# A change to a kernel

A Trainium2 kernel in raw Bass. Each change is traced through the code before it is run; then its result is given, and at the end why.

## The inputs

From the reference program:

~~~python
D_MODEL = 2048
BATCH = 1
SEQ = 512
DEPTH = 1
DEC_BATCH = 8
DEC_SEQ = 1
PAST_LEN = 4096
PAGE_SIZE = 128
EPS = 1e-6
NEG_INF = -1e30
MIX_WIDTH = D_MODEL
A_GROUPS = 4
A_DIM = 128
A_WIDTH = A_GROUPS * A_DIM
CHUNK = 128
B_HEADS = 16
B_KV_HEADS = 2
B_HEAD_DIM = 64
GQA = B_HEADS // B_KV_HEADS
B_WIDTH = B_HEADS * B_HEAD_DIM
B_KV_WIDTH = B_KV_HEADS * B_HEAD_DIM
WINDOW = 128
N_BUCKETS = 32
MAX_DISTANCE = 128
C_HEADS = 4
C_QK_DIM = 64
C_V_DIM = 128
C_QK_WIDTH = C_HEADS * C_QK_DIM
C_WIDTH = C_HEADS * C_V_DIM
MLSTM_CHUNK = 64
IN_SPLITS = (A_WIDTH, A_WIDTH, B_WIDTH, B_KV_WIDTH, B_KV_WIDTH,
             C_QK_WIDTH, C_QK_WIDTH, C_WIDTH, C_WIDTH, C_HEADS, C_HEADS)
IN_WIDTH = sum(IN_SPLITS)
IN_OFFSETS = tuple(int(o) for o in np.cumsum(IN_SPLITS)[:-1])
D_FF = 5632
CONV_W = 3
kernel_name = "hybrid_sgu_swa_mlstm_convffn_step"
~~~

The reference program's inputs, by name, type and shape:

~~~text
x_prompt: float32 [1, 512, 2048]
x_sample: float32 [8, 1, 2048]
cache_swa_k: float32 [1, 8, 128, 2, 64]
cache_swa_v: float32 [1, 8, 128, 2, 64]
state_mlstm_C: float32 [1, 8, 4, 64, 128]
state_mlstm_n: float32 [1, 8, 4, 64]
state_mlstm_m: float32 [1, 8, 4]
state_ffn_conv: float32 [1, 8, 2, 11264]
rel_bias: float32 [32, 16]
norm1: float32 [1, 2048]
w_in: float32 [1, 2048, 3848]
a_v_gain: float32 [1, 512]
a_spatial_w: float32 [1, 4, 128, 128]
a_spatial_b: float32 [1, 4, 128]
b_q_gain: float32 [1, 64]
b_k_gain: float32 [1, 64]
b_sinks: float32 [1, 16]
c_gate_bias: float32 [1, 8]
c_h_gain: float32 [1, 512]
w_out: float32 [1, 2048, 2048]
norm2: float32 [1, 2048]
w_up: float32 [1, 2048, 11264]
ffn_conv_w: float32 [1, 3, 11264]
ffn_conv_b: float32 [1, 11264]
w_down: float32 [1, 5632, 2048]
~~~

## The kernel

This version passes the check below. Parts that the changes do not touch are left out, as marked.

~~~python
from contextlib import ExitStack
import numpy as np
import concourse.bass as bass
from concourse import mybir
F32 = mybir.dt.float32
F32R = mybir.dt.float32r
ACT = mybir.ActivationFunctionType
ALU = mybir.AluOpType
AX_X = mybir.AxisListType.X
P = 128
D = 2048
KC = D // P
T = 512
S = 8
N = T + S
NH = N // 2
NB = T // P
EPS = 1e-6
NEG = -1e30
IN_W = 3848
FF = 5632
F2 = 2 * FF
FC = FF // P
GC = 4
NG = FC // GC
WINDOW = 128
NBUCKET = 32
Z_CQ, Z_CK, Z_CV, Z_CO, Z_AV, Z_BK, Z_BV, Z_BQ, Z_AU, Z_N = 0, 2, 4, 8, 12, 16, 17, 18, 26, 30
COL_C, COL_AV, COL_BK, COL_BQ, COL_AU, COL_G = 2304, 512, 2048, 1024, 0, 3840
SLICE0 = 11
K_ORDER = [4 * c + k for k in range(4) for c in range(4)]
MIX_TILES = [Z_AU + i for i in range(4)] + [Z_BQ + i for i in range(8)] + [Z_CO + i for i in range(4)]
U_OUT = Z_N
U_FFN = U_OUT + KC
U_GRP = 2 * GC
U_ALL = U_FFN + NG * (U_GRP + GC)
def bucket_of(dist):
    n = max(dist, 0)
    if n < NBUCKET // 2:
        return n
    large = NBUCKET // 2 + int(np.float32(np.log(np.float32(n) / np.float32(16))) / np.log(8.0) * 16)
    return min(large, NBUCKET - 1)
def bucket_table():
    e = np.zeros((NBUCKET + 1, 384), np.float32)
    for w in range(384):
        dist = 255 - w
        e[bucket_of(dist) if 0 <= dist < WINDOW else NBUCKET, w] = 1.0
    return e
def hybrid_layer(nc, io):
# ... lines 50 to 53 left out
        def __init__(self, start, size):
            self.start, self.end, self.at = start, start + size, start
        def again(self):
            return Region(self.start, self.end - self.start)
        def take(self, name, shape, dt=F32):
            size = int(np.prod(shape[1:])) * 4
            size = (size + 31) // 32 * 32
            assert self.at + size <= self.end, (name, self.at + size - self.end)
            t = nc.alloc_sbuf_tensor_at(name, shape, dt, offset=self.at)
            self.at += size
            return t
    ACTB = 2 * KC * N * 4
    XB = KC * N * 4
# ... lines 67 to 101 left out
    zT = z1.take("zT", [P, Z_N, N])
# ... lines 103 to 107 left out
    ps = ctx.enter_context(nc.psum_tensor("ps", [P, 8, 512], F32))
    spill = nc.dram_tensor("x_spill", [P, KC * N], F32, kind="Internal").ap()
    BIAS_PITCH = (P + 1) * 384
    bias_rows = nc.dram_tensor("bias_rows", [16, P + 1, 384], F32, kind="Internal").ap()
    def sem(name):
        return ctx.enter_context(nc.semaphore(name))
    out_done = sem("out_done")
    stores = [0]
    def stored():
        stores[0] += 16
        return 16
# ... lines 119 to 135 left out
    def qslot(t, k):
        return t[:, k, :, :]
    def rawq(k, s):
        return raw[:, s, :].rearrange("p (c k n) -> p c k n", c=4, k=4)[:, :, k, :]
    def pair(b):
        return ps[:, b:b + 2, 0:NH]
    def halves(ap):
        return ap.rearrange("p (h n) -> p h n", h=2)
    w_in, w_out, w_up, w_down = io["w_in"], io["w_out"], io["w_up"], io["w_down"]
    def cols_of(w, col):
        return w[:, bass.ds(col, P)].rearrange("(c p) n -> p c n", p=P)
    def down_of(row, m):
        return w_down[bass.ds(row, GC * P), 512 * m:512 * m + 512].rearrange("(c p) n -> p c n", p=P)
    def unit_dst(u, down):
        if down:
            return raw[:, u, :].rearrange("p (c n) -> p c n", c=GC)
        return raw[:, u, :].rearrange("p (c n) -> p c n", c=KC)
# ... lines 153 to 231 left out
    def s(name):
        if name not in sems:
            sems[name] = sem(name)
        return sems[name]
# ... lines 236 to 240 left out
    DIAG = [0, 512, 896, 1152]
    SCORE_AT = [(5, 0), (6, 0), (7, 0), (6, 384)]
    USED_IN = 4 + 4 * Z_N
    USED_OUT = 4 + 4 * U_FFN
    class Chain:
        def __init__(self, eng, semaphore):
            self.eng, self.sem, self.n = eng, semaphore, 0
        def __call__(self, ins):
            self.n += 1
            ins.then_inc(self.sem, 1)
            self.eng.wait_ge(self.sem, self.n)
    out_count = [0]
    def store(eng, dst, src):
        out_count[0] += 16
        eng.dma_start(dst, src).then_inc(out_done, 16)
    def barrier(eng, k):
        eng.drain().then_inc(stage, 1)
        eng.wait_ge(stage, 4 * k)
    def begun(eng):
        eng.sem_inc(begins)
    def heads_of(ap, q):
        return ap.rearrange("p (k q b) -> p q k b", q=2, b=S)[:, q]
    LAST_SLICE = 29
    NORM_SLICES = {24: (0, 1), 25: (2, 3), 26: (4, 5), 27: (6,), 28: (7, 8)}
    def b_tile(k):
        return (Z_BQ + k - 1, GBQ) if k else (Z_BK, GBK)
    def squares_act(act, g):
        for k in NORM_SLICES.get(g, ()):
            act.wait_ge(z_free, b_tile(k)[0] + 3)
            if k >= 2:
                act.wait_ge(s("norm_var"), k - 1)
            nc.scalar.activation(nsq[:, k % 2, :], zT[:, b_tile(k)[0], 0:T], ACT.Square).then_inc(s("norm_sq"), 1)
    def roots_act(act, g):
        for k in NORM_SLICES.get(g, ()):
            act.wait_ge(s("norm_var"), k + 1)
            nc.scalar.activation(nvar[:, k % 2, :], nvar[:, k % 2, :], ACT.Sqrt).then_inc(s("norm_root"), 1)
    def norms_pe(pe, g):
        for k in NORM_SLICES[g]:
            pe.wait_ge(s("norm_sq"), k + 1)
            mm = nc.tensor.matmul(ps[:, 6 + k % 2, :], pairones[:], nsq[:, k % 2, :], start=True, stop=True)
        return mm
# ... lines 282 to 296 left out
    def _(pe):
        def unit_mm(q0, bank, before=None):
            for k in range(4):
                pe.wait_ge(w_lo, q0 + (k + 1))
                if before is not None:
                    before(k)
                tile_mm(k, bank, whi, wlo)
        def tile_mm(k, bank, w_h, w_l, x_h=None, x_l=None):
            x_h, x_l = x_h or act_hi, x_l or act_lo
            for kind, (w, x) in enumerate(((w_h, x_h), (w_h, x_l), (w_l, x_h))):
                for c in range(4):
                    for h in range(2):
                        mm = nc.tensor.matmul(ps[:, bank + h, 0:NH], w[:, k, c, :],
                                              x[:, 4 * c + k, h * NH:(h + 1) * NH],
                                              start=(k == 0 and kind == 0 and c == 0),
                                              stop=(k == 3 and kind == 2 and c == 3))
            mm.then_inc(w_used, 1)
# ... lines 314 to 351 left out
        def keys_and_values(g):
            for i in range(2):
                h = 2 * (g - SLICE0) + i
                for j in range(NB):
                    nc.tensor.transpose(ps[:, 4 + i, j * P:(j + 1) * P], zT[:, Z_CV + h, j * P:(j + 1) * P], ident[:])
            for j in range(NB):
                t = nc.tensor.transpose(ps[:, 6, j * P:(j + 1) * P], zT[:, Z_CK + g - SLICE0, j * P:(j + 1) * P], ident[:])
            if g > SLICE0:
                for h in range(4):
                    t = nc.tensor.transpose(ps[0:S, 7, h * P:(h + 1) * P], zT[:, Z_CV + h, T:N], ident[:])
                return t
            pe.wait_ge(s("c_rows"), 1)
# ... lines 364 to 369 left out
                                     gs[:].rearrange("p a b -> p (a b)"), start=True, stop=True)
            for h in range(4):
                t = nc.tensor.matmul(ps[:, 7, 128 + S * h:128 + S * (h + 1)], sel[:, h, :], gi[:, 7, T:N],
                                     start=True, stop=True)
            return t
        def scores(h):
            r, t2 = 64 * (h % 2), h // 2
            nc.tensor.matmul(ps[:, 4, :], sel[:, h, :], gi[:, 6, 0:T], start=True, stop=True)
            for j in range(NB):
                b, at = SCORE_AT[j]
                mm = nc.tensor.matmul(ps[:, b, at:at + T - j * P], zT[r:r + 64, Z_CK + t2, j * P:(j + 1) * P],
                                      zT[r:r + 64, Z_CQ + t2, j * P:T], start=True, stop=True)
            return mm
        def outputs(h):
            for j in range(NB):
                p_j = pmat[:, DIAG[j]:DIAG[j] + T - j * P]
                nc.tensor.matmul(ps[:, 5, j * P:T], vtok[:, j, h, 0:P], p_j, start=(j == 0), stop=(j == NB - 1))
                nc.tensor.matmul(ps[:, 6, j * P:T], ones[:], p_j, start=(j == 0), stop=(j == NB - 1))
            mm = nc.tensor.matmul(ps[:, 4, :], sel[:, h, :], gi[:, 7, 0:T], start=True, stop=True)
            if h == 0:
                for hp in range(2):
                    mm = nc.tensor.transpose(ps[0:S, 7, hp * P:(hp + 1) * P], kws[:, hp, :], ident[:])
            if h == 1:
                for hh in range(4):
                    r = 64 * (hh % 2)
                    for j in range(NB):
                        mm = nc.tensor.matmul(ps[r:r + 64, 7, 129 * (hh // 2):129 * (hh // 2) + 129], kw[:, j, hh, :],
                                              vtok[:, j, hh, :], start=(j == 0), stop=(j == NB - 1))
            return mm
        def outer(hp):
            pe.wait_ge(s("c_vm"), 2 * hp + 2)
            for q in range(2):
                for half in range(2):
                    mm = nc.tensor.matmul(ps[64 * q:64 * q + 64, 4 + half, :], k8[:, hp * P + 64 * q:hp * P + 64 * q + 64],
                                          vm[:, q, half * 512:half * 512 + 512], start=True, stop=True)
            return mm
        def memory_out():
            for h in range(4):
                r = 64 * (h % 2)
                for b in range(S):
                    nc.tensor.matmul(ps[:, 4 + h % 2, S * h + b:S * h + b + 1], cst[r:r + 64, 2 * b + h // 2, :],
                                     zT[r:r + 64, Z_CQ + h // 2, T + b:T + b + 1], start=True, stop=True)
                mm = nc.tensor.matmul(ps[:, 4 + h % 2, 64 + S * h:64 + S * (h + 1)], ones[r:r + 64, :],
                                      nq[r:r + 64, h // 2, :], start=True, stop=True)
            return mm
        def late(g):
            if g == 21:
                for b, squares in ((4, nsq), (5, nsqa)):
                    pe.wait_ge(s("row_sq"), b - 3)
                    for c in range(4):
                        mm = nc.tensor.matmul(ps[0:4, b, :], band[:, 3 - c:7 - c], squares[:, c, :],
                                              start=(c == 0), stop=(c == 3))
                pe.wait_ge(s("ws_in"), 16)
                for c in range(4):
                    mm = nc.tensor.transpose(ps[:, 6, c * P:(c + 1) * P], ws[:, c, :], ident[:])
            if g in (22, 23):
                for c in range(4):
                    mm = nc.tensor.matmul(ps[:, 4 + c, :], sel[:, c, :], head_rows[:, g - 22, :], start=True, stop=True)
            if g in (24, 25):
                outer(g - 24)
            if g == 26:
                memory_out()
            if g in (27, 28):
                for i in range(2):
                    for j in range(NB):
                        nc.tensor.transpose(ps[:, 4 + i, j * P:(j + 1) * P],
                                            zT[:, Z_AV + 2 * (g - 27) + i, j * P:(j + 1) * P], ident[:])
            if g in NORM_SLICES:
                mm = norms_pe(pe, g)
            if g == 27:
                pe.wait_ge(s("dec_sq"), 1)
                nc.tensor.matmul(ps[:, 7, 0:8 * S], ones[:], dsq[:, 0:8, :], start=True, stop=True)
                mm = nc.tensor.matmul(ps[:, 7, 8 * S:18 * S], pairones[:], dsq[:, 8:18, :], start=True, stop=True)
            if g == 29:
                pe.wait_ge(s("a_wst"), 1)
                for c in range(4):
                    for j in range(NB):
                        mm = nc.tensor.matmul(ps[:, 4 + c, j * P:(j + 1) * P], vnt[:, j, c, :], wst[:, c, :],
                                              start=True, stop=True)
            return mm
        def slice_pe(g):
            if g > SLICE0:
                pe.wait_ge(slice_read, g - SLICE0)
            if g < SLICE0 + 2:
                mm = keys_and_values(g)
            elif g < SLICE0 + 10:
                h = (g - SLICE0 - 2) // 2
                mm = outputs(h) if (g - SLICE0) % 2 else scores(h)
            else:
                mm = late(g)
            mm.then_inc(slice_mm, 1)
        def new_keys():
            pe.wait_ge(slice_read, Z_N - 1 - SLICE0)
            pe.wait_ge(z_free, Z_N + 1)
            nc.tensor.transpose(ps[:, 0, 0:P], zT[:, Z_BK, T - P:T], ident[:])
            nc.tensor.transpose(ps[0:S, 0, 128:256], zT[:, Z_BK, T:N], ident[:])
            nc.tensor.transpose(ps[0:S, 0, 256:384], zT[:, Z_BV, T:N], ident[:]).then_inc(s("b_t"), 1)
            for j in range(NB):
                t = nc.tensor.transpose(ps[:, 1, j * P:(j + 1) * P], zT[:, Z_BV, j * P:(j + 1) * P], ident[:])
            t.then_inc(s("b_t"), 1)
        slice_pe(SLICE0)
        for u in range(SLICE0 + 1, Z_N):
            pe.wait_ge(z_free, u + 1)
            unit_mm(4 * u, 2 * (u % 2))
            if u == Z_N - 1:
                new_keys()
            slice_pe(u)
        pe.wait_ge(z_free, Z_N + 2)
        pe.wait_ge(s("kc_in"), 16 * 4)
        for b in range(S):
            t = nc.tensor.transpose(ps[:, 2 + b // 4, (b % 4) * P:(b % 4 + 1) * P], kc_[:, b, :], ident[:])
        t.then_inc(s("b_kct"), 1)
        pe.wait_ge(s("b_kct_read"), 2)
        pe.wait_ge(s("b_q8"), 1)
        for b in range(S):
            mm = nc.tensor.matmul(ps[:, 2, b * 16:b * 16 + 16], kct[:, b, :], qb_[:, b, :], start=True, stop=True)
        mm.then_inc(s("b_s8"), 1)
        pe.wait_ge(slice_read, LAST_SLICE - SLICE0 + 1)
        for c in range(4):
            t = nc.tensor.transpose(ps[0:S, 5, c * P:(c + 1) * P], zT[:, Z_AV + c, T:N], ident[:])
        t.then_inc(s("a_v8"), 1)
        pe.wait_ge(s("b_s8_read"), 1)
        nc.tensor.transpose(ps[:, 3, 0:P], s_t[:], ident[:]).then_inc(s("b_s8t"), 1)
        pe.wait_ge(s("b_p8"), 1)
        nc.tensor.transpose(ps[:, 2, 0:P], s_s[:, 0:P], ident[:]).then_inc(s("b_p8t"), 1)
        pe.wait_ge(s("b_p8t_read"), 1)
        for b in range(S):
            mm = nc.tensor.matmul(ps[:, 3, b * 16:b * 16 + 16], vc_[:, b, :], p_t[:, b * 16:b * 16 + 16],
                                  start=True, stop=True)
        mm.then_inc(s("b_o8"), 1)
        pe.wait_ge(s("b_vk"), 1)
        with pe.Fori(0, 2) as it:
            first = it * 16
            def qk(n):
                kv, sl, i = n // 8, n // 4 % 2, n % 4
                pe.wait_ge(s("b_pair"), it * 4 + (n // 4 + 1))
                pe.wait_ge(s("b_sc_free"), first + (n + 1))
                for r in range(2):
                    lo = 0 if i else P
                    mm = nc.tensor.matmul(ps[:, 4 - 2 * r + n % 2, lo:256],
                                          qst[64 * r:64 * r + 64, sl, i * P:(i + 1) * P],
                                          kd[64 * r:64 * r + 64, kv, (i - 1) * P + lo:(i + 1) * P],
                                          start=True, stop=True)
                mm.then_inc(s("b_qk"), 1)
            def turn(n):
                i = n % 4
                pe.wait_ge(s("b_prob"), first + (n + 1))
                pe.wait_ge(s("b_pt"), first + (n + 1))
                for r in range(2):
                    for kb in range(0 if i else 1, 2):
                        t = nc.tensor.transpose(ps[:, 6, (2 * r + kb) * P:(2 * r + kb + 1) * P],
                                                sx[:, n % 4, r, kb * P:(kb + 1) * P], ident[:])
                t.then_inc(s("b_turn"), 1)
            def pv(n):
                kv, i = n // 8, n % 4
                pe.wait_ge(s("b_pt"), first + (n + 2))
                pe.wait_ge(s("b_o_free"), first + (n + 1))
                for r in range(2):
                    for kb in range(0 if i else 1, 2):
                        mm = nc.tensor.matmul(ps[64 * r:64 * r + 64, 7 * (n % 2), 0:P],
                                              vtb[:, i - 1 + kb, 64 * kv:64 * kv + 64],
                                              pt[:, n % 2, (2 * r + kb) * P:(2 * r + kb + 1) * P],
                                              start=(kb == 0 or i == 0), stop=(kb == 1))
                mm.then_inc(s("b_o"), 1)
            for n in range(16 + 3):
                if n < 16:
                    qk(n)
                if 2 <= n < 18:
                    turn(n - 2)
                if n >= 3:
                    pv(n - 3)
        pe.wait_ge(s("b_ended"), 2)
        barrier(pe, 1)
        for u in range(2):
            pe.wait_ge(z_free, U_OUT + u + 1)
            unit_mm(4 * (U_OUT + u), 2 * u,
                    before=(lambda k: pe.wait_ge(mix_lo, 4 * (k + 1))) if u == 0 else None)
        with pe.Fori(U_OUT // 2 + 1, U_FFN // 2) as i:
            for u in range(2):
                pe.wait_ge(z_free, i * 2 + (u + 1))
                unit_mm(i * 8 + 4 * u, 2 * u)
        def up_mm(q0, bank, before=None):
            for k in range(4):
                pe.wait_ge(w_lo, q0 + (k + 1))
                if before is not None:
                    before(k)
                tile_mm(k, bank, whi, wlo, h2_hi, h2_lo)
        def down_mm(q0, d0):
            for k in range(4):
                pe.wait_ge(w_lo, q0 + (k + 1))
                pe.wait_ge(s("d_add"), d0 + (k + 1))
                b = 4 + 2 * (k % 2)
                for kind, (w, x) in enumerate(((whi, g_hi), (whi, g_lo), (wlo, g_hi))):
                    for c in range(4):
                        for h in range(2):
                            mm = nc.tensor.matmul(ps[:, b + h, 0:NH], w[:, k, c, :], x[:, c, h * NH:(h + 1) * NH],
                                                  start=(kind == 0 and c == 0), stop=(kind == 2 and c == 3))
                mm.then_inc(w_used, 1)
                yield k
        def first_up(k):
            pe.wait_ge(s("h2_lo"), 13 + k)
        def sum_squares():
            pe.wait_ge(s("o_sum"), KC)
            for h in range(2):
                mm = nc.tensor.matmul(ps[:, 4 + h, 0:NH], ones[:], ssum[:, h * NH:(h + 1) * NH], start=True, stop=True)
            mm.then_inc(s("o_sum_mm"), 1)
        def turn_params(grp, d0):
            pe.wait_ge(s("par_in"), grp * 48 + 48)
            if d0 is not None:
                pe.wait_ge(s("d_add"), d0 + 2)
                begun(pe)
            for c in range(2 * GC):
                t = nc.tensor.transpose(ps[:, 6, 20 * c:20 * c + 20], par_rows[:, c // GC, (c % GC) * P:(c % GC + 1) * P],
                                        ident[0:20, 0:20])
            t.then_inc(s("par_turn"), 1)
        def up_units(q0, use0, j, before=None, params=None):
            for u in range(2):
                pe.wait_ge(z_free, use0 + (2 * j + u + 1))
                up_mm(q0 + 4 * u, 2 * u, before if u == 0 else None)
                if before is not None and u == 0:
                    sum_squares()
                if params is not None and u == (0 if before is None else 1):
                    turn_params(*params)
        up_units(4 * U_FFN, U_FFN, 0, first_up, (0, None))
        for j in range(1, GC):
            up_units(4 * U_FFN + 8 * j, U_FFN, j)
        with pe.Fori(1, NG) as i:
            q0, use0 = i * 48 + 4 * (U_FFN + U_GRP - 12), i * 8 + U_FFN
            up_units(q0, use0, 0, None, (i, i * 16 - 16))
            pe.wait_ge(s("par_ready"), i + 1)
            pe.wait_ge(s("g_lo"), i * GC)
            for m in range(GC):
                for _ in down_mm(q0 + (8 + 4 * m), i * 16 + (4 * m - 16)):
                    pass
            for j in range(1, GC):
                up_units(q0 + (16 + 8 * j), use0, j)
        def turn_tail(r):
            b = 2 + r % 2
            if r >= 2:
                pe.wait_ge(s("t_read"), r - 1)
            for c in range(4):
                t = nc.tensor.transpose(ps[0:S + 2, b, c * P:(c + 1) * P], ztail[:, 4 * r + c, :], ident[:])
            t.then_inc(s("t_turn"), 1)
        def turn_y(dt):
            pe.wait_ge(s("d_add"), (NG - 1) * 16 + dt + 3)
            if dt >= 2:
                pe.wait_ge(s("y_read"), dt - 1)
            for j in range(NB):
                t = nc.tensor.transpose(ps[:, dt % 2, j * P:(j + 1) * P], xT[:, dt, j * P:(j + 1) * P], ident[:])
            t.then_inc(s("y_turn"), 1)
        pe.wait_ge(z_free, U_FFN + 8 * NG + 2)
        tails = iter(range(FC // 2))
        for _ in range(6):
            turn_tail(next(tails))
        pe.wait_ge(s("g_lo"), NG * GC)
        for m in range(GC):
            for k in down_mm(4 * (U_ALL - GC + m), (NG - 1) * 16 + 4 * m):
                if 4 * m + k >= 1:
                    turn_y(4 * m + k - 1)
                    turn_tail(next(tails))
        turn_y(15)
        turn_tail(next(tails))
        assert next(tails, None) is None
        pe.wait_ge(s("t_read"), FC // 2)
        for q in range(4):
            if q == 0:
                pe.wait_ge(s("d_add"), NG * 16 + 2)
            for c in range(4):
                t = nc.tensor.transpose(ps[0:S, 4 + q, c * P:(c + 1) * P], xT[:, 4 * q + c, T:N], ident[:])
        t.then_inc(s("y8_turn"), 1)
    @block.scalar
    def _(act):
        link = Chain(act, chain_a)
        def q_hi(q, k, slot, landed):
            if k == 0:
                act.wait_ge(raw_in[slot], landed)
            act.wait_ge(w_used, q + 1)
            nc.scalar.activation(whi[:, k, :, :], rawq(k, slot), ACT.Copy)\
                .then_inc(w_hi, 1)
        def unit_hi(q0, slot, landed):
            for k in range(4):
                q_hi(q0 + k, k, slot, landed)
        for rows, name, a, b in (((0, 16), "norm1", 0, D), ((16, 32), "norm2", 0, D),
                                 ((32, 36), "a_v_gain", 0, 512), ((36, 40), "c_h_gain", 0, 512)):
            act.dma_start(vrow[rows[0]:rows[1], :], io[name].rearrange("l (c p) -> (l c) p", p=P)).then_inc(vec_in, 16)
        for row, name in ((40, "b_q_gain"), (41, "b_k_gain")):
            for h in range(2):
                act.dma_start(vrow[row:row + 1, 64 * h:64 * h + 64], io[name]).then_inc(vec_in, 16)
        for idx in range(0, 16, 2):
            i, c4 = idx // 4, idx % 4
            act.wait_ge(x_tr, idx + 1)
# ... lines 661 to 670 left out
        for c in K_ORDER:
            nc.scalar.activation(act_hi[:, c, :], xT[:, c, :], ACT.Copy, scale=vecs[:, G1 + c:G1 + c + 1]).then_inc(h_hi, 1)
        def hi_pairs(first, last):
            with act.Fori(first, last) as i:
                unit_hi(i * 8 + 4, 1, i * 16 + 16)
                unit_hi(i * 8 + 8, 0, i * 16 + 32)
# ... lines 677 to 700 left out
        def values(g):
            for i in range(2):
                nc.scalar.activation(vtok[:, :, 2 * (g - SLICE0) + i, 0:P], ps[:, 4 + i, :].rearrange("p (j n) -> p j n", j=NB),
                                     ACT.Copy).then_inc(s("c_v_read"), 1)
                yield
            if g > SLICE0:
                nc.scalar.activation(v8[:], ps[0:S, 7, :], ACT.Copy).then_inc(s("c_v_read"), 1)
        def decays(h):
            act.wait_ge(s("c_masked"), h + 1)
            for j in range(NB):
                b_j = ct[:, j, h:h + 1]
                last = nc.scalar.activation(dmat[:, DIAG[j]:DIAG[j] + P], tmpm[:, j * P:(j + 1) * P], ACT.Exp, bias=b_j)
                if j < NB - 1:
                    last = nc.scalar.activation(dmat[:, DIAG[j] + P:DIAG[j] + T - j * P], ps[:, 4, (j + 1) * P:T],
                                                ACT.Exp, bias=b_j)
            last.then_inc(s("c_decay"), 1)
            yield
        def outputs(h):
            nc.scalar.activation(qab[:], ps[:, 6, :], ACT.Abs).then_inc(s("c_abs"), 1)
            yield
            if h == 1:
                act.wait_ge(s("c_mem_read"), 1)
                for q in range(2):
                    store(act, io["C_prompt"].rearrange("l b (k two) d e -> two d (l b k) e", two=2)[q],
                          cout[64 * q:64 * q + 64, :, 0:P])
                    store(act, io["n_prompt"].rearrange("l b (k two) d -> two d (l b k)", two=2)[q],
                          cout[64 * q:64 * q + 64, :, P])
        def after_heads():
            act.wait_ge(z_free, Z_AV + 4 + 2)
            link(nc.scalar.activation(zT[:, Z_AV:Z_AV + 4, :], zT[:, Z_AV:Z_AV + 4, :], ACT.Gelu))
            yield
            act.wait_ge(s("c_head"), 4)
            for q in range(2):
                act.dma_start(cst[64 * q:64 * q + 64, :, :],
                              io["state_mlstm_C"].rearrange("l b (k two) d e -> two d (l b k) e", two=2)[q])\
                    .then_inc(s("c_in"), 16)
            nc.scalar.activation(nsq[:], zT[:, Z_CV:Z_CV + 4, 0:T], ACT.Square).then_inc(s("row_sq"), 1)
            yield
            nc.scalar.activation(nsqa[:], zT[:, Z_AV:Z_AV + 4, 0:T], ACT.Square).then_inc(s("row_sq"), 1)
        def late(g):
# ... lines 741 to 745 left out
            if g == 22:
                act.dma_start(kc_[1:P, :, :], io["cache_swa_k"][0, :, 1:P].rearrange("b w h d -> w b (h d)")).then_inc(s("kc_in"), 16)
                nc.scalar.activation(zT[:, Z_CO:Z_CO + 4, :], zT[:, Z_CO:Z_CO + 4, :], ACT.Sigmoid).then_inc(s("c_sig"), 1)
                yield
            if g == 24:
# ... lines 751 to 771 left out
            if g == 26:
                act.wait_ge(s("c_num8_read"), 1)
                act.wait_ge(z_free, Z_BQ + 8 + 2)
                nc.scalar.activation(dsq[:, 0:4, :], zT[:, Z_CV:Z_CV + 4, T:N], ACT.Square)
                nc.scalar.activation(dsq[:, 4:18, :], zT[:, Z_AV:Z_AV + 14, T:N], ACT.Square).then_inc(s("dec_sq"), 1)
            if g in (28, 29):
                first = Z_AU + 2 * (g - 28)
                act.wait_ge(z_free, first + 2 + 2)
                nc.scalar.activation(zT[:, first:first + 2, :], zT[:, first:first + 2, :], ACT.Gelu).then_inc(s("a_gelu"), 1)
        def slice_act(g):
            act.wait_ge(slice_mm, g - SLICE0 + 1)
            if g < SLICE0 + 2:
                yield from values(g)
            elif g < SLICE0 + 10:
                h = (g - SLICE0 - 2) // 2
                yield from (outputs(h) if (g - SLICE0) % 2 else decays(h))
                if g == 20:
                    yield from after_heads()
            else:
                yield from late(g)
# ... lines 792 to 836 left out
        act.wait_ge(s("b_o8_read"), 1)
        with act.Fori(0, 2) as it:
            first = it * 16
            def exps(n):
                lo = 0 if n % 4 else P
                act.wait_ge(s("b_max"), first + (n + 1))
                for r in range(2):
                    e = nc.scalar.activation(sx[:, n % 4, r, lo:257], sx[:, n % 4, r, lo:257], ACT.Exp,
                                             bias=mxn[:, n % 4, r, 1:2], accum_out=mxn[:, n % 4, r, 2:3])
                e.then_inc(s("b_exp"), 1)
            def read_turn(n):
                lo = 0 if n % 4 else P
                act.wait_ge(s("b_turn"), first + (n + 5))
                act.wait_ge(s("b_o"), first + (n + 1))
                nc.scalar.activation(pt[:, n % 2, :].rearrange("p (r k) -> p r k", r=2)[:, :, lo:256],
                                     ps[:, 6, :].rearrange("p (r k) -> p r k", r=2)[:, :, lo:256], ACT.Copy)\
                    .then_inc(s("b_pt"), 1)
            for n in range(16 + 2):
                if n < 16:
                    exps(n)
                if n >= 2:
                    read_turn(n - 2)
        act.wait_ge(s("b_pt"), 33)
        act.wait_ge(out_done, out_count[0])
        act.wait_ge(s("b_ended"), 2)
# ... lines 862 to 864 left out
        def residual(n, u, tile):
            act.wait_ge(z_free, n + (Z_N + 3))
            nc.scalar.activation(ssq[:, u, :], xT[:, tile, :].rearrange("p a n -> p (a n)"), ACT.Square).then_inc(s("o_sq"), 1)
            nc.scalar.activation(h2_hi[:, tile, :].rearrange("p a n -> p (a n)"), xT[:, tile, :].rearrange("p a n -> p (a n)"),
                                 ACT.Copy, scale=gain2[:, u:u + 1]).then_inc(s("h2_hi"), 1)
# ... lines 870 to 874 left out
        def norm_root(n, j):
            act.wait_ge(s("o_mean"), 1)
            nc.scalar.activation(rs2[:], rs2[:], ACT.Sqrt).then_inc(s("o_root"), 1)
        def start_g(n, j):
            act.wait_ge(s("f_zg"), n + 1)
            if j == 0:
                act.wait_ge(s("par_turn"), n_group + 1)
                nc.scalar.activation(cpar[:].rearrange("p a c n -> p (a c n)"), ps[:, 6, 0:40 * GC], ACT.Copy)\
                    .then_inc(s("par_ready"), 1)
                act.wait_ge(s("par_ready"), n_group + 1)
            nc.scalar.activation(cg[:], zg[:, 2:], ACT.Identity, scale=cpar[:, 0, j, 18:19], bias=cpar[:, 0, j, 19:20])\
                .then_inc(s("f_tg"), 1)
        def start_a(n, j):
            act.wait_ge(s("f_za"), n + 1)
            nc.scalar.activation(ca[:], za[:, 2:], ACT.Identity, scale=cpar[:, 1, j, 18:19], bias=cpar[:, 1, j, 19:20])\
                .then_inc(s("f_ta"), 1)
        def silu(n, j):
            act.wait_ge(s("f_cg"), n + 1)
            nc.scalar.activation(cg[:], cg[:], ACT.Silu).then_inc(s("f_silu"), 1)
        def gated_hi(n, j):
            act.wait_ge(s("f_m"), n + 1)
            nc.scalar.activation(g_hi[:, j, :], gm[:], ACT.Copy).then_inc(s("g_hi"), 1)
# ... lines 897 to 920 left out
        def read_tail(r):
            act.wait_ge(s("t_turn"), r + 1)
            nc.scalar.activation(trow[:, 512 * r:512 * r + 512], ps[0:S + 2, 2 + r % 2, :], ACT.Copy).then_inc(s("t_read"), 1)
# ... lines 924 to 941 left out
    def read_y(dve, dt):
        dve.wait_ge(s("y_turn"), dt + 1)
        nc.vector.tensor_copy(ytok[:, :, dt * P:(dt + 1) * P], ps[:, dt % 2, :].rearrange("p (j n) -> p j n", j=NB))\
            .then_inc(s("y_read"), 1)
    @block.vector
    def _(dve):
        link = Chain(dve, chain_v)
        mult, add, sub, mx = ALU.mult, ALU.add, ALU.subtract, ALU.max
        tt, stt, ts = nc.vector.tensor_tensor, nc.vector.scalar_tensor_tensor, nc.vector.tensor_scalar
# ... lines 951 to 983 left out
        dve.wait_ge(rs_ready, 1)
        def read_pairs(first, last):
            with dve.Fori(first, last) as i:
                for u in range(2):
                    dve.wait_ge(w_used, i * 8 + (4 * u + 8))
                    tt(zT[:, bass.ds(i * 2 + u, 1), :].rearrange("p a (h n) -> p (a h) n", h=2), pair(2 * u),
                       halves(rs1[:]), mult).then_inc(z_free, 1)
# ... lines 991 to 1019 left out
        link(nc.vector.memset(vtok[:, :, :, P:P + 1], 1.0))
        read_pairs(4, (SLICE0 + 1) // 2)
        def keys(t2):
            if t2 == 0:
                link(nc.vector.tensor_copy(ct[:].rearrange("p a b -> p (a b)"), ps[:, 7, 0:32]))
                link(nc.vector.tensor_copy(cs[:].rearrange("p a b -> p (a b)"), ps[:, 7, 64:96]))
                link(nc.vector.tensor_copy(emts[:], ps[:, 7, 128:160]))
            for q in range(2):
                h = 2 * t2 + q
                tt(kw[:, :, h, :], ps[:, 6, :].rearrange("p (j d) -> p j d", j=NB)[:, :, 64 * q:64 * q + 64],
                   ct[:, 4:8, h:h + 1].broadcast_to([P, NB, 64]), mult)
            if t2 == 1:
                dve.wait_ge(s("n_in"), 32)
                link(tt(kws[:], zT[:, Z_CK:Z_CK + 2, T:N], cs[:, :, 0:S], mult))
                n_kb = ns[:].rearrange("p (b k) -> p k b", k=2)
                link(tt(n_kb, n_kb, cs[:, :, S:2 * S], mult))
                link(tt(n_kb, n_kb, kws[:], add))
                link(tt(nq[:], zT[:, Z_CQ:Z_CQ + 2, T:N], n_kb, mult))
            dve.wait_ge(s("c_v_read"), (2, 5)[t2])
        def scores(h):
            if h == 0:
                dve.wait_ge(out_done, 32)
            tt(tmpm[:].rearrange("p (j n) -> p j n", j=NB), ps[:, 4, :].rearrange("p (j n) -> p j n", j=NB),
               causal[:].rearrange("p (j n) -> p j n", j=1).broadcast_to([P, NB, P]), add).then_inc(s("c_masked"), 1)
            dve.wait_ge(s("c_decay"), h + 1)
            for j in range(NB):
                n, (b, at) = T - j * P, SCORE_AT[j]
                stt(out=pmat[:, DIAG[j]:DIAG[j] + n], in0=ps[:, b, at:at + n], scalar=0.125,
                    in1=dmat[:, DIAG[j]:DIAG[j] + n], op0=mult, op1=mult)
        def outputs(h):
            if h == 0:
                nc.vector.tensor_copy(k8[:], ps[0:S, 7, 0:256])
            if h == 1:
                nc.vector.tensor_copy(cout[:].rearrange("p a b -> p (a b)"), ps[:, 7, 0:258]).then_inc(s("c_mem_read"), 1)
            dve.wait_ge(s("c_abs"), h + 1)
            link(tt(den[:], qab[:], ps[:, 4, :], mx))
            link(nc.vector.reciprocal(den[:], den[:]))
            tt(zT[:, Z_CV + h, 0:T], ps[:, 5, :], den[:], mult).then_inc(s("c_head"), 1)
        def late(g):
            if g == 21:
                for b in (4, 5):
                    o = ts(head_rows[:, b - 4, :], ps[0:4, b, :], 1.0 / P, EPS, mult, add)
                o.then_inc(s("row_var"), 1)
                dve.wait_ge(s("row_root"), 1)
                link(nc.vector.reciprocal(head_rows[:], head_rows[:]))
                dve.wait_ge(s("a_wt_read"), 1)
            if g in (22, 23):
                tile, gain = ((Z_CV, GCH), (Z_AV, GAV))[g - 22]
                for c in range(4):
                    stt(out=zT[:, tile + c, 0:T], in0=zT[:, tile + c, 0:T], scalar=vecs[:, gain + c:gain + c + 1],
                        in1=ps[:, 4 + c, :], op0=mult, op1=mult)
            if g in (24, 25):
                for half in range(2):
                    c_v = cst[:].rearrange("p (b k) e -> p k b e", k=2)[:, g - 24, 4 * half:4 * half + 4, :]
                    link(tt(c_v, c_v, ps[:, 4 + half, :].rearrange("p (b e) -> p b e", b=4), add))
            if g in (23, 24):
                for q in range(2):
                    h = 2 * (g - 23) + q
                    tt(vm[:, q, :].rearrange("p (b e) -> p b e", b=S),
                       v8[:, h * P:(h + 1) * P].rearrange("p (a e) -> p a e", a=1).broadcast_to([S, S, P]),
                       ident[0:S, 0:S].rearrange("p (b a) -> p b a", a=1).broadcast_to([S, S, P]), mult)\
                        .then_inc(s("c_vm"), 1)
            if g == 22:
                dve.wait_ge(s("c_in"), 32)
                for hp in range(2):
                    c_v = cst[:].rearrange("p (b k) e -> p k b e", k=2)[:, hp, :, :]
                    link(tt(c_v, c_v, cs[:, hp, S:2 * S].rearrange("p (b a) -> p b a", a=1).broadcast_to([P, S, P]), mult))
            if g == 26:
                dve.wait_ge(s("c_abs8"), 1)
                link(tt(hs[:, 1, :], hs[:, 0, :], emts[:], mx))
                link(nc.vector.reciprocal(hs[:, 2, :], hs[:, 1, :]))
                for q in range(2):
                    o = tt(zT[:, Z_CV:Z_CV + 4, T:N].rearrange("p (k q) b -> p q k b", q=2)[:, q],
                           heads_of(ps[:, 4 + q, 0:32], q), heads_of(hs[:, 2, :], q), mult)
                o.then_inc(s("c_num8_read"), 1)
            norms_dve(dve, g, link)
            if g in (27, 28):
                dve.wait_ge(s("a_vt_read"), g - 26)
            if g == 27:
                ts(dvar[:, 0:8, :], ps[:, 7, 0:8 * S].rearrange("p (c b) -> p c b", b=S), 1.0 / P, EPS, mult, add)
                ts(dvar[:, 8:18, :], ps[:, 7, 8 * S:18 * S].rearrange("p (c b) -> p c b", b=S), 1.0 / 64, EPS, mult, add)\
                    .then_inc(s("dec_var"), 1)
                dve.wait_ge(s("dec_root"), 1)
                link(nc.vector.reciprocal(dvar[:], dvar[:]))
                normed = [(Z_CV + c, 1, c, GCH + c) for c in range(4)] + [(Z_AV + c, 1, 4 + c, GAV + c) for c in range(4)]
                normed += [(Z_BK, 1, 8, GBK), (Z_BQ, 8, 10, GBQ)]
                for tile, n, at, gain in normed:
                    o = stt(out=zT[:, tile:tile + n, T:N], in0=zT[:, tile:tile + n, T:N], scalar=vecs[:, gain:gain + 1],
                            in1=dvar[:, at:at + n, :], op0=mult, op1=mult)
                link(o)
            if g == 28:
                dve.wait_ge(s("a_in"), 32)
                for c in range(4):
                    o = ts(asmp[:, c, :], zT[:, Z_AV + c, T:N], w00[:, c:c + 1], bbc[:, c, 0:1], mult, add)
            if g == 29:
                for c in range(4):
                    link(tt(amix[:].rearrange("p (j n) -> p j n", j=NB), ps[:, 4 + c, :].rearrange("p (j n) -> p j n", j=NB),
                            bbc[:, c:c + 1, :].broadcast_to([P, NB, P]), add))
                    dve.wait_ge(s("a_gelu"), c // 2 + 1)
                    link(tt(zT[:, Z_AU + c, 0:T], zT[:, Z_AU + c, 0:T], amix[:], mult))
                tt(zT[:, Z_AU:Z_AU + 4, T:N], zT[:, Z_AU:Z_AU + 4, T:N], asmp[:], mult)
        def slice_dve(g):
            dve.wait_ge(slice_mm, g - SLICE0 + 1)
            if g < SLICE0 + 2:
                keys(g - SLICE0)
            elif g < SLICE0 + 10:
                h = (g - SLICE0 - 2) // 2
                (outputs if (g - SLICE0) % 2 else scores)(h)
            else:
                late(g)
            dve.drain().then_inc(slice_read, 1)
            dve.wait_ge(slice_read, g - SLICE0 + 1)
        def b_operands():
            for kv in range(2):
                for q in range(2):
                    nc.vector.tensor_copy(kd[64 * q:64 * q + 64, kv, :], zT[64 * kv:64 * kv + 64, Z_BK, :])
            link(nc.vector.memset(qb_[:], 0.0))
            for kv in range(2):
                for q in range(2):
                    o = nc.vector.tensor_copy(
                        qb_[64 * kv:64 * kv + 64, :, :].rearrange("p b (u q) -> p q u b", q=2)[:, q, 4 * kv:4 * kv + 4, :],
                        zT[64 * q:64 * q + 64, Z_BQ + 4 * kv:Z_BQ + 4 * kv + 4, T:N])
            o.then_inc(s("b_q8"), 1)
        slice_dve(SLICE0)
        for u in range(SLICE0 + 1, Z_N):
            dve.wait_ge(w_used, 4 * u + 8)
            tt(halves(zT[:, u, :]), pair(2 * (u % 2)), halves(rs1[:]), mult).then_inc(z_free, 1)
            if u == Z_N - 1:
                b_operands()
            slice_dve(u)
        for name, credit in (("b_o", 2), ("b_pt", 1), ("b_turn", 4), ("b_sc_free", 2), ("b_o_free", 2)):
            dve.nop().then_inc(s(name), credit)
        dve.wait_ge(s("b_vk_a"), 1)
        dve.wait_ge(s("b_q8"), 1)
        dve.drain().then_inc(s("b_vk"), 1)
        dve.wait_ge(s("c_sig"), 1)
        for h in range(4):
            tt(zT[:, Z_CO + h, :], zT[:, Z_CV + h, :], zT[:, Z_CO + h, :], mult)
        dve.wait_ge(s("b_in"), 64)
        dve.wait_ge(s("b_s8t"), 1)
        link(nc.vector.tensor_copy(s_s[:, P:P + 1], bsink[:]))
        link(nc.vector.tensor_tensor_reduce(out=s_s[:, 0:P], in0=ps[:, 3, 0:P], in1=bias_s[:], scale=0.125,
                                            scalar=s_s[:, P:P + 1], op0=add, op1=mx, accum_out=mxn[:, 0, 0, 0:1]))
        ts(mxn[:, 0, 0, 1:2], mxn[:, 0, 0, 0:1], -1.0, None, mult).then_inc(s("b_max8"), 1)
        dve.wait_ge(s("b_exp8"), 1)
        link(nc.vector.reciprocal(mxn[:, 0, 0, 3:4], mxn[:, 0, 0, 2:3]))
        ts(s_s[:, 0:P], s_s[:, 0:P], mxn[:, 0, 0, 3:4], None, mult).then_inc(s("b_p8"), 1)
        dve.wait_ge(s("b_o8"), 1)
        for kv in range(2):
            for q in range(2):
                o = nc.vector.tensor_copy(
                    zT[64 * q:64 * q + 64, Z_BQ + 4 * kv:Z_BQ + 4 * kv + 4, T:N],
                    ps[64 * kv:64 * kv + 64, 3, 0:P].rearrange("p (b u q) -> p q u b", q=2, u=8)[:, q, 4 * kv:4 * kv + 4, :])
        o.then_inc(s("b_o8_read"), 1)
        dve.wait_ge(s("b_o8_read"), 1)
        STEPS = 16 * 2
        with dve.Fori(0, 2) as it:
            first = it * 16
            mine = it * STEPS
            told = [0]
            def then(ins):
                told[0] += 1
                ins.then_inc(s("b_steps"), 1)
                dve.wait_ge(s("b_steps"), mine + told[0])
            def score(n):
                sl, lo = n // 4 % 2, 0 if n % 4 else P
                u = it * 2 + (4 * (n // 8) + sl)
                if n % 4 == 0:
                    nc.vector.tensor_copy(qst[:, sl, 0:T], zT[:, bass.ds(u + Z_BQ, 1), 0:T].rearrange("p a n -> p (a n)"))\
                        .then_inc(s("b_pair"), 1)
                    dve.wait_ge(bias_in[sl], it * 32 + (16 * (n // 8) + 16))
                dve.wait_ge(s("b_turn"), first + (n + 1))
                begun(dve)
                then(nc.vector.tensor_copy(sx[:, n % 4, :, 256], sinkbc[:, bass.ds(u * 2, 2)]))
                dve.wait_ge(s("b_qk"), first + (n + 1))
                begun(dve)
                for r in range(2):
                    ins = nc.vector.tensor_tensor_reduce(
                        out=sx[:, n % 4, r, lo:256], in0=ps[:, 4 - 2 * r + n % 2, lo:256],
                        in1=bst[:, sl, r, lo:256], scale=0.125, scalar=sx[:, n % 4, r, 256:257], op0=add, op1=mx,
                        accum_out=mxn[:, n % 4, r, 0:1])
                ins.then_inc(s("b_sc_free"), 1)
                dve.wait_ge(s("b_sc_free"), first + (n + 3))
                ts(mxn[:, n % 4, :, 1], mxn[:, n % 4, :, 0], -1.0, None, mult).then_inc(s("b_max"), 1)
            def scale(n):
                lo = 0 if n % 4 else P
                dve.wait_ge(s("b_exp"), first + (n + 1))
                then(nc.vector.reciprocal(mxn[:, n % 4, :, 3], mxn[:, n % 4, :, 2]))
                for r in range(2):
                    ins = ts(sx[:, n % 4, r, lo:256], sx[:, n % 4, r, lo:256], mxn[:, n % 4, r, 3:4], None, mult)
                ins.then_inc(s("b_prob"), 1)
            def read_o(n):
                u = it * 2 + (4 * (n // 8) + n // 4 % 2)
                dve.wait_ge(s("b_o"), first + (n + 3))
                begun(dve)
                nc.vector.tensor_copy(zT[:, bass.ds(u + Z_BQ, 1), (n % 4) * P:(n % 4 + 1) * P].rearrange("p a n -> p (a n)"),
                                      ps[:, 7 * (n % 2), 0:P]).then_inc(s("b_o_free"), 1)
            for n in range(16 + 4):
                if n < 16:
                    score(n)
                if 1 <= n < 17:
                    scale(n - 1)
                if n >= 4:
                    read_o(n - 4)
            assert told[0] == STEPS
        dve.wait_ge(s("b_o_free"), 34)
        dve.drain().then_inc(s("b_ended"), 2)
        barrier(dve, 1)
        for i, c in enumerate(K_ORDER):
            dve.wait_ge(mix_hi, i + 1)
            tt(act_lo[:, c, :], zT[:, MIX_TILES[c], :], act_hi[:, c, :].bitcast(F32), sub).then_inc(mix_lo, 1)
        dve.wait_ge(spilled, 32)
        dve.wait_ge(mix_lo, KC)
        link(nc.vector.memset(ssum[:], 0.0))
        def one(ap):
            return ap.rearrange("p a n -> p (a n)")
        def residual(i, u):
            n = i * 2 + (u - U_OUT)
            tile = bass.ds(n, 1)
            begun(dve)
            nc.vector.tensor_copy(gain2[:, u:u + 1], vecs[:, bass.ds(n + G2, 1)])
            dve.wait_ge(w_used, i * 8 + (4 * u + 8))
            x2 = xT[:, tile, :].rearrange("p a (h n) -> p (a h) n", h=2)
            tt(x2, pair(2 * u), x2, add).then_inc(z_free, 1)
            dve.wait_ge(z_free, n + (Z_N + 3))
            dve.wait_ge(s("o_sq"), n + 1)
            tt(ssum[:], ssum[:], ssq[:, u, :], add).then_inc(s("o_sum"), 1)
            dve.wait_ge(s("h2_hi"), n + 1)
            stt(out=one(h2_lo[:, tile, :]), in0=one(xT[:, tile, :]), scalar=gain2[:, u:u + 1],
                in1=one(h2_hi[:, tile, :]).bitcast(F32), op0=mult, op1=sub).then_inc(s("h2_lo"), 1)
            dve.wait_ge(s("h2_lo"), n + 1)
        with dve.Fori(U_OUT // 2, U_FFN // 2) as i:
            for u in range(2):
                residual(i, u)
        dve.wait_ge(w_used, USED_OUT)
        link(nc.vector.memset(zg[:, 0:2], 0.0))
        link(nc.vector.memset(za[:, 0:2], 0.0))
        dve.wait_ge(s("o_sum_mm"), 1)
        ts(halves(rs2[:]), pair(4), 1.0 / D, EPS, mult, add).then_inc(s("o_mean"), 1)
        dve.nop().then_inc(s("d_add"), 2)
        dve.wait_ge(s("o_root"), 1)
        link(nc.vector.reciprocal(rs2[:], rs2[:]))
        def ffn_group_dve(u0, n0, d0, base, tail, with_down):
            told = [0]
            def then(ins):
                told[0] += 1
                ins.then_inc(s("f_steps"), 1)
                dve.wait_ge(s("f_steps"), base + told[0])
            def read(n, half, unit, j):
                z, name, bank = ((zg, "f_zg", 0), (za, "f_za", 2))[half]
                dve.wait_ge(w_used, u0 * 4 + (4 * unit + 8))
                tt(halves(z[:, 2:]), pair(bank), halves(rs2[:]), mult).then_inc(s(name), 1)
                dve.wait_ge(s(name), n + 1)
                begun(dve)
                nc.vector.tensor_copy(ztail[:, bass.ds(tail(half, j), 1), :].rearrange("p a n -> p (a n)"), z[:, T:])\
                    .then_inc(z_free, 1)
            def conv(n, half, j):
                z, c_, name = ((zg, cg, "f_tg"), (za, ca, "f_ta"))[half]
                par = cpar[:, half, j, :]
                dve.wait_ge(s(name), n + 1)
                old = par[:, 0:16].rearrange("p (b t) -> p t b", t=2)
                for tap, from_col in ((1, 1), (0, 0)):
                    stt(out=c_[:, T:N], in0=old[:, tap, :], scalar=par[:, 16 + tap:17 + tap], in1=c_[:, T:N],
                        op0=mult, op1=add)
                    ins = stt(out=c_[:, 0:T], in0=z[:, from_col:from_col + T], scalar=par[:, 16 + tap:17 + tap],
                              in1=c_[:, 0:T], op0=mult, op1=add)
                    if tap:
                        then(ins)
                if half:
                    then(ins)
                else:
                    ins.then_inc(s("f_cg"), 1)
            def gate(n, j):
                dve.wait_ge(s("f_silu"), n + 1)
                if isinstance(n, int) and n == 0:
                    pass
                tt(gm[:], cg[:], ca[:], mult).then_inc(s("f_m"), 1)
                dve.wait_ge(s("f_m"), n + 1)
            def lo(n, j):
                dve.wait_ge(s("g_hi"), n + 1)
                tt(g_lo[:, j, :], gm[:], g_hi[:, j, :].bitcast(F32), sub).then_inc(s("g_lo"), 1)
            def down(m, k):
                e = 4 * m + k
                dve.wait_ge(w_used, u0 * 4 + (4 * (2 + m) + k + 5))
                x2 = halves(xT[:, e, :])
                tt(x2, pair(4 + 2 * (k % 2)), x2, add).then_inc(s("d_add"), 1)
# ... lines 1306 to 1334 left out
    def _(pool):
# ... lines 1336 to 1360 left out
        g.then_inc(wg_lo, 1)
        def split_pairs(first, last):
            with pool.Fori(first, last) as i:
                for u in range(2):
                    for k in range(4):
                        pool.wait_ge(w_hi, i * 8 + (4 * u + k + 1))
                        nc.gpsimd.tensor_tensor(wlo[:, k, :, :], rawq(k, u), whi[:, k, :, :].bitcast(F32),
                                                ALU.subtract).then_inc(w_lo, 1)
# ... lines 1369 to 1380 left out
        def load_pair(sources, split, down=False):
            for u in range(2):
                if split is not None:
                    sp.wait_ge(w_lo, split + 4 * u)
                sp.dma_start(unit_dst(u, down), sources[u]).then_inc(raw_in[u], 16)
# ... lines 1386 to 1417 left out
        def params_of(name, col):
            flat = {"state_ffn_conv": "l b j f -> (l b j) f", "ffn_conv_w": "l j f -> (l j) f", "ffn_conv_b": "l f -> l f"}
            return io[name].rearrange(flat[name]).rearrange("r (h f) -> r h f", h=2)[:, :, bass.ds(col, GC * P)]
        def load_group(grp, col, split, with_down):
            def up(j):
                return [cols_of(w_up, col + j * P), cols_of(w_up, col + (FF + j * P))]
# ... lines 1424 to 1454 left out
_INS = ["x_prompt", "x_sample", "cache_swa_k", "cache_swa_v", "state_mlstm_C", "state_mlstm_n", "state_mlstm_m",
# ... lines 1456 to 1458 left out
_OUTS = [("y_prompt", (1, T, D)), ("y_sample", (S, 1, D)),
# ... lines 1460 to 1464 left out
def kernel(**inputs):
# ... lines 1466 to 1470 left out
    io = {n[3:]: nc.dram_tensor(n, a.shape, F32, kind="ExternalInput").ap() for n, a in arrays.items()}
    for n in ("w_in", "w_out", "w_up", "w_down"):
        io[n] = io[n][0]
    for n, shape in _OUTS:
        io[n] = nc.dram_tensor(f"out_{n}", shape, F32, kind="ExternalOutput").ap()
# ... lines 1476 to 1479 left out
~~~

## The check

Each version is built for the chip and then run in the instruction-level simulator with its race detector on. The run must end, and the outputs must be finite and agree with the reference within bounds. A version can fail by a data race, a semaphore race, a deadlock, NaN or inf, wrong values, a read of memory that it has not written, or a refusal by the build. The simulator fills memory that was never written with NaN and refuses most reads of bytes that still belong to an earlier tile. The race detector takes semaphore waits and drains, with what follows from them, as order. Queue order serves between TensorE's matmuls and transposes, except in the row-tile case below; on another engine it does not order a compute instruction's write after an earlier compute instruction's read, whatever the distance. It also counts as data races, when nothing orders them, two engines on one PSUM bank and 32-partition quadrant, reads included; two matmuls from different row tiles of one tiling mode into one bank and quadrant; and two Pool instructions in which different Q7 cores both read or both write the same 16 partitions, the cores being counted from each operand's start partition. A wait on an engine's compute instruction covers its earlier compute instructions. Most reads of SBUF or PSUM bytes last written under another tensor's name are refused, padding included.

## Change 1, to the kernel above

~~~diff
--- before.py
+++ after.py
@@ -502,7 +502,8 @@
             first = it * 16
             def qk(n):
                 kv, sl, i = n // 8, n // 4 % 2, n % 4
-                pe.wait_ge(s("b_pair"), it * 4 + (n // 4 + 1))
+                if i == 0:
+                    pe.wait_ge(s("b_pair"), it * 4 + (n // 4 + 1))
                 pe.wait_ge(s("b_sc_free"), first + (n + 1))
                 for r in range(2):
                     lo = 0 if i else P
@@ -522,7 +523,6 @@
                 t.then_inc(s("b_turn"), 1)
             def pv(n):
                 kv, i = n // 8, n % 4
-                pe.wait_ge(s("b_pt"), first + (n + 2))
                 pe.wait_ge(s("b_o_free"), first + (n + 1))
                 for r in range(2):
                     for kb in range(0 if i else 1, 2):
@@ -1152,9 +1152,6 @@
         dve.wait_ge(s("b_vk_a"), 1)
         dve.wait_ge(s("b_q8"), 1)
         dve.drain().then_inc(s("b_vk"), 1)
-        dve.wait_ge(s("c_sig"), 1)
-        for h in range(4):
-            tt(zT[:, Z_CO + h, :], zT[:, Z_CV + h, :], zT[:, Z_CO + h, :], mult)
         dve.wait_ge(s("b_in"), 64)
         dve.wait_ge(s("b_s8t"), 1)
         link(nc.vector.tensor_copy(s_s[:, P:P + 1], bsink[:]))
@@ -1164,6 +1161,9 @@
         dve.wait_ge(s("b_exp8"), 1)
         link(nc.vector.reciprocal(mxn[:, 0, 0, 3:4], mxn[:, 0, 0, 2:3]))
         ts(s_s[:, 0:P], s_s[:, 0:P], mxn[:, 0, 0, 3:4], None, mult).then_inc(s("b_p8"), 1)
+        dve.wait_ge(s("c_sig"), 1)
+        for h in range(4):
+            tt(zT[:, Z_CO + h, :], zT[:, Z_CV + h, :], zT[:, Z_CO + h, :], mult)
         dve.wait_ge(s("b_o8"), 1)
         for kv in range(2):
             for q in range(2):
~~~

### Trace

1. The diff by hunk.
 - Hunk 1, `qk(n)`: the PE wait on `b_pair` is executed only when `i == 0`. Buffers concerned: `qst[:, sl]`, read by PE and written by VectorE.
 - Hunk 2, `pv(n)`: the PE wait `b_pt >= first + (n + 2)` is removed. Buffers: `pt[:, n % 2]`, read by PE and written by ScalarE in `read_turn`; PSUM banks 0 and 7 for the output.
 - Hunks 3 and 4, VectorE: the `c_sig` wait and the four products into `zT[:, Z_CO + h]` move from before the `b_in` wait to after the `b_p8` increment, ahead of the `b_o8` wait.

2. Hunk 1: can a `qk` with i = 1, 2, 3 read `qst` too early? The old value is `it * 4 + (n // 4 + 1)`. For n = 0..3 in trip 0 it is 1 each time; for n = 4..7 it is 2; for n = 12..15 it is 4; in trip 1, n = 12..15 gives 8. The value changes only at i = 0, where the wait remains, and the PE sequencer executes waits in queue order. The counter never falls inside the loop. Closed by the kept wait `if i == 0:`.

3. Hunk 2: who fills `pt`? `read_turn(n)` copies bank 6 into `pt[:, n % 2, :]` and does `.then_inc(s("b_pt"), 1)`. VectorE supplied a credit of 1, so `read_turn(n)` finishing brings `b_pt` to first + n + 2. The removed wait was exactly that value. Does another PE wait imply it?

4. The PE loop is `for n in range(16 + 3)`: `qk(n)` if n < 16, `turn(n - 2)` if 2 <= n < 18, `pv(n - 3)` if n >= 3. `turn(m)` waits `b_pt >= first + (m + 1)`.
 - n = 3: `turn(1)` waits first + 2; `pv(0)` needs first + 2. Covered.
 - n = 10: `turn(8)` waits first + 9; `pv(7)` needs first + 9. Covered.
 - n = 17: `turn(15)` waits first + 16; `pv(14)` needs first + 16. Covered.
 - n = 18: no `qk` and no `turn`; `pv(15)` needs first + 17. The highest `b_pt` value waited for so far in this trip is first + 16, which is `read_turn(14)`.

5. Can `pv(15)` be ordered by its remaining wait, `b_o_free >= first + 16`? The credit is 2, so `read_o(m)` brings it to first + m + 3, and first + 16 is `read_o(13)`. On VectorE, `read_o(13)` runs at its n = 17, after `scale(15)` at n = 16, and waits `b_o >= first + 16`, which with credit 2 is `pv(13)` done. That chain holds ScalarE's `exps(15)` through `b_exp`, but not `read_turn(15)`, which ScalarE issues at its n = 17. Nothing in the chain waits for it.

6. What does `read_turn(15)` wait for? `b_turn >= first + 20`, meaning `turn(15)` done under credit 4, and `b_o >= first + 16`, meaning `pv(13)` done. So after `turn(15)`, ScalarE writes `pt[:, 1, :]` from bank 6 while PE runs `pv(14)` on slot 0 and then `pv(15)` on slot 1. For n = 15, i = 3, so `pv(15)` reads all four 128-column blocks of slot 1, and the activation writes the same columns with lo = 0. A ScalarE write and a PE read of the same SBUF bytes therefore have no edge between them. The PE instruction queue does not order ScalarE. This occurs in trip 0 and again in trip 1. Stale content would be the probabilities of n = 13, giving a bad last query block.

7. Does the reverse reuse stay ordered? `read_turn(n)` still waits `b_o >= first + (n + 1)`, which is `pv(n - 2)` done, so slot reuse is held. Bank 7 for `pv(15)` was released by `read_o(13)`. These close.

8. Hunks 3 and 4: is `c_sig` reachable at the new place? ScalarE increments it at g == 22, long before `b_exp8`, so no cycle. The products read `Z_CV` and write `Z_CO`; the following VectorE copies write `Z_BQ` tiles, which are disjoint. Operands remain SBUF on VectorE with unchanged shapes. Readers of the `Z_CO` products are the mix tiles after `barrier`, and `dve.drain().then_inc(s("b_ended"), 2)` stands before it. The PE work released by `b_p8` uses `s_s`, `p_t` and `vc_`, not these tiles. The lines around the ScalarE mix copy are left out, but VectorE's own drain covers completion.

9. Weighing: hunk 1 and the moved products hold. The dropped `b_pt` wait is redundant for `pv(0)` to `pv(14)` and is the only order for `pv(15)`. The missing edge exists on every schedule, so the race detector is expected to report `pt[:, 1]`, ahead of any value comparison.

Verdict before the run: it fails with a data race (chance of passing: 3 in 100).

### Result

The version failed with a data race.

~~~text
RaceCondition: Single-core race (core 0)
WRITE(pt_124) without proper synchronization with prior op READ(pt_124) which is PE instruction #3466, but this WRITE is only synchronized with PE instructions through #3461.
Prior Instruction I-3178 :  PE Matmult wait:S[b_o_free]>=R[PE_tmp_3141] out=[dt.float32@ps_set+3584:[[4096, 64], [1, 128]]] in=[dt.float32@pt_124_set+512:[[1024, 128], [1, 128]], dt.float32@vtb_121_set+320:[[512, 128], [1, 64]]] start_tensor_calc=True stop_tensor_calc=False tile_size=(128, 64) tile_position=(0, 0) 
Current Instruction I-7192 : ACT Activation wait:S[b_o]>=R[Activation_tmp_7162] out=[dt.float32@pt_124_set+512:[[1024, 128], [1, 512]]] in=[dt.float32@ps_set+3072:[[4096, 128], [1, 512]], 0, 1, 0] func=ActivationFunctionType.Copy  update:S[b_pt]++1
Prior Instruction Traceback:
  File 
~~~

## Trying a fix

Steps 4 to 6 found it. ACT's write is `read_turn(15)`, synchronized through #3461, the last transpose of `turn(15)`. Four `pv(14)` matmuls follow, so PE #3466 is `pv(15)`'s first: `pt` offset 512 is slot 1, `vtb` offset 320 block 2, `kv` 1.

~~~diff
--- before.py
+++ after.py
@@ -524,4 +524,6 @@
             def pv(n):
                 kv, i = n // 8, n % 4
+                if n == 15:
+                    pe.wait_ge(s("b_pt"), first + (n + 2))
                 pe.wait_ge(s("b_o_free"), first + (n + 1))
                 for r in range(2):
~~~

At `n == 15` the wait for `first + 17` puts `read_turn(15)` before the `pv(15)` reads in both trips; `pv(0)` to `pv(14)` keep the order from `turn`. No cycle arises, since `read_turn(15)` needs only `turn(15)` and `pv(13)`, both issued earlier. No count changes. The remaining risk is a second fault in the moved products or the thinned `b_pair` wait, and both traced clean. Chance of passing: 95 in 100.

The patched version passed the check.

The run confirms that the one restored wait per trip removes the race with the other hunks kept, and that no second fault shows in the simulator; the patched version was not run on a chip. The patch cures the fault and gives up only the removal at `n == 15`, where `pv(15)` again waits for `read_turn(15)`. The thinned `b_pair` wait and the moved products passed together; neither was tested alone.

## Why change 1 failed

The deciding rule is that a read of what another engine wrote needs a wait that covers the producer; it rests on the check and on the Trainium skill's architecture page, which calls unsynchronized access by engines to the same memory a real hazard. Before the change, `pe.wait_ge(s("b_pt"), first + (n + 2))` stood in `pv` for each block, the last included. A chip would be exposed too: `pv(15)` could read block 13's probabilities (not run).

The trace in hindsight. Steps 4 to 6 decided it, and the recounts of `b_pt`, `b_o`, `b_turn` and `b_o_free` hold. The report names the missing order as write after read, the same absent edge that step 6 describes. The patched version keeps the `b_pair` condition and the moved products, so the run agrees with steps 2 and 8 for the simulator, though no run tested either alone. Step 8 leaned partly on left-out lines for `b_exp8` and the ScalarE mix copy.

To carry over. When a wait is dropped from a software-pipelined loop because another stage's wait implies it, check the drain iterations, where that other stage no longer runs and the last item loses its cover.
